# A change to a kernel

A Trainium2 kernel in Tile. Each change is traced through the code before it is run; then its result is given, and at the end why.

## The inputs

From the reference program:

~~~python
D_MODEL = 1024
BATCH = 1
SEQ = 1024
DEPTH = 1
GDN_HEADS = 4
GDN_DK = 128
GDN_DV = 128
GDN_CONV = 4
GDN_CHUNK = 64
NSA_HEADS = 8
NSA_KV_HEADS = 2
NSA_DH = 64
CMP_BLOCK = 32
CMP_STRIDE = 16
CMP_HIDDEN = 256
SEL_BLOCK = 64
SEL_TOPK = 16
SEL_Q_BLOCK = 64
WINDOW = 512
WIN_Q_BLOCK = 128
FORCE_SCORE = 1e9
D_FF = 2816
FFN_CONV = 3
DN_ALPHA = (2 * DEPTH) ** 0.25
DN_BETA = (8 * DEPTH) ** -0.25
LN_EPS = 1e-5
RMS_EPS = 1e-6
GDN_QK = GDN_HEADS * GDN_DK
GDN_VW = GDN_HEADS * GDN_DV
NSA_QW = NSA_HEADS * NSA_DH
NSA_KVW = NSA_KV_HEADS * NSA_DH
IN_SIZES = (GDN_QK, GDN_QK, GDN_VW, GDN_VW, GDN_HEADS, GDN_HEADS,
            NSA_QW, NSA_KVW, NSA_KVW, NSA_KVW, NSA_KVW, NSA_KVW, NSA_KVW, 3 * NSA_HEADS,
            2 * D_MODEL)
D_IN = sum(IN_SIZES)
IN_SPLIT = [int(v) for v in np.cumsum(IN_SIZES)[:-1]]
kernel_name = "hybrid_gdn_nsa_convffn_deepnorm"
~~~

The reference program's inputs, by name, type and shape:

~~~text
x: float32 [1, 1024, 1024]
w_in: float32 [1, 1024, 5408]
gdn_conv_w: float32 [1, 4, 1536]
gdn_a_log: float32 [1, 4]
gdn_dt_bias: float32 [1, 4]
gdn_norm_w: float32 [1, 128]
cmp_pos_k: float32 [1, 32, 64]
cmp_w1_k: float32 [1, 2048, 256]
cmp_w2_k: float32 [1, 256, 64]
cmp_pos_v: float32 [1, 32, 64]
cmp_w1_v: float32 [1, 2048, 256]
cmp_w2_v: float32 [1, 256, 64]
w_branch_gdn: float32 [1, 512, 1024]
w_branch_nsa: float32 [1, 512, 1024]
w_out: float32 [1, 1024, 1024]
ln1_g: float32 [1, 1024]
ln1_b: float32 [1, 1024]
w_up: float32 [1, 1024, 5632]
ffn_conv_w: float32 [1, 3, 5632]
w_down: float32 [1, 2816, 1024]
ln2_g: float32 [1, 1024]
ln2_b: float32 [1, 1024]
~~~

## The kernel

This version passes the check below. Parts that the changes do not touch are left out, as marked.

~~~python
import functools
import itertools
import math
from contextlib import ExitStack
import concourse.bass as bass
import concourse.tile as tile
from concourse import mybir
from concourse.masks import make_identity
from concourse._compat import with_exitstack
F32 = mybir.dt.float32
F32R = mybir.dt.float32r
BF = mybir.dt.bfloat16
I32 = mybir.dt.int32
AF = mybir.ActivationFunctionType
OP = mybir.AluOpType
AX = mybir.AxisListType
T = 1024
D = 1024
NT = T // 128
KT = D // 128
NFF = 2816 // 128
KD = NFF // 2
# ... lines 23 to 31 left out
PRE = [0.0, 0.07, 0.1, 0.14, 0.8] + [0.82 + 0.05 * i for i in range(8)]
SCAN = [1.2 + 0.085 * i for i in range(8)] + [1.88, 1.93, 1.99]
PAIRS = ["kq0", "vz0", "m", "kq1", "vz1", "m", "kq2", "vz2", "m", "m", "kq3", "vz3", "m", "m", "m", "m"]
SPAN = 9.0
class Node:
    def __init__(self, eng, dur, fn, deps, take, give, seq, lat, due, node, grow, prio):
        self.engs = eng if isinstance(eng, dict) else {eng: dur}
        self.fn, self.deps, self.take, self.give = fn, [d for d in deps if d is not None], list(take), list(give)
        self.seq, self.lat, self.due, self.node, self.grow, self.prio = seq, lat, due, node, grow, prio
        self.got, self.tok, self.eng, self.start, self.end, self.dur = {}, {}, None, None, None, min(self.engs.values())
    def emit(self):
        self.fn(self if self.node else self.eng)
class Plan:
    LAT = {"PE": .25, "A": .15, "V": .15, "G": .15, "S": 1.6, "X": 0}
    def __init__(self, engines):
        self.engines, self.nodes, self.pools = engines, [], {}
    def pool(self, name, n=0, tokens=None):
        self.pools[name] = list(tokens) if tokens is not None else [0] * n
    def add(self, eng, dur, fn, deps=(), take=(), give=(), seq=False, lat=None, due=None, node=False, grow=(), prio=0):
# ... lines 51 to 118 left out
HS = (slice(0, 512), slice(512, 1024))
ALPHA = 2.0 ** 0.25
BIG = 1e30
C_GQ, C_GK, C_GV, C_Z, C_BA, C_NQ = 0, 512, 1024, 1536, 2048, 2056
C_KC, C_VC, C_KS, C_VS, C_KW, C_VW, C_MIX = 2568, 2696, 2824, 2952, 3080, 3208, 3360
@with_exitstack
def hybrid_block_kernel(ctx: ExitStack, tc: tile.TileContext, x, w_in, gdn_conv_w, gdn_a_log,
# ... lines 126 to 129 left out
    PE, V, A, G = nc.tensor, nc.vector, nc.scalar, nc.gpsimd
    x2 = x[0]
    out2 = out[0]
    w_in, w_up, w_down, w_out = w_in[0], w_up[0], w_down[0], w_out[0]
    w_a, w_b = w_branch_gdn[0], w_branch_nsa[0]
# ... lines 135 to 141 stand in the diff
    pb_cm = ps_cm.enter_context(ExitStack())
    def banks(name, n):
        return pb_cm.enter_context(tc.tile_pool(name=name, bufs=n, space=bass.MemoryType.PSUM, reuse_waits="tile"))
    psb = banks("psb", 2)
    dram = ctx.enter_context(tc.tile_pool(name="dram", bufs=1, space=bass.MemoryType.DRAM))
    def big():
        return psb.tile([128, 1024], F32, name="big", tag="big")
    def one_bank():
        return psb.tile([128, 512], F32, name="bk", tag="bk")
    def sm():
        return pss.tile([128, 512], F32, name="sm", tag="sm")
    def wtile():
        return stream.tile([128, 1024], F32, name="w", tag="w")
    def htile(tag):
        return stream.tile([128, 1024], F32R, name=tag, tag=tag)
    def split(w, n=1024):
        wh, wl = htile("wh"), htile("wl")
        A.activation(wh[:, :n], w[:, :n], AF.Copy)
        G.tensor_tensor(wl[:, :n], w[:, :n], wh[:, :n].bitcast(F32), op=OP.subtract)
        return wh, wl
    def load_cols(w, c0, nk, n=128):
        t = wtile()
        nc.sync.dma_start(t[:, :nk * n].rearrange("p (k c) -> p k c", c=n),
                          w.rearrange("(k p) c -> p k c", p=128)[:, :, c0:c0 + n])
        return t
    def mm(o, a, b, start=True, stop=True):
        PE.matmul(o, a, b, start=start, stop=stop, skip_group_check=True)
    ident = const.tile([128, 128], F32, name="ident")
    make_identity(nc, ident)
    identr = const.tile([128, 128], F32R, name="identr")
    V.tensor_copy(identr, ident)
    def xblock(name, pool=S6):
        return pool.tile([128, 2, 4, 512], F32R, name=name, tag="s")
    XK = {(kh, hf): xblock(f"xK{kh}{hf}") for hf in range(2) for kh in range(2)}
    class Blocks:
        def __init__(self, p, hf):
            self.p, self.hf = "hl".index(p), hf
        def __getitem__(self, i):
            return XK[i[1] // 4, self.hf][i[0], self.p, i[1] % 4, i[2]]
    xT = {(p, hf): Blocks(p, hf) for hf in range(2) for p in "hl"}
    def row_bcast(src, n, name, pool=const, tag=None):
        t = pool.tile([128, n], F32, name=name, tag=tag or name)
        nc.sync.dma_start(t, bass.AP(tensor=src.tensor, offset=src.offset, ap=[[0, 128], [1, n]]))
        return t
    def asel(o, i, pattern, op, fill, base, cm):
        G.affine_select(out=o, in_=i, pattern=pattern, compare_op=op, fill=fill, base=base,
                        channel_multiplier=cm)
    S7_cm = ctx.enter_context(ExitStack())
    S7 = S7_cm.enter_context(tc.tile_pool(name="s7", bufs=1))
    gmask_cm = ctx.enter_context(ExitStack())
    gmask = gmask_cm.enter_context(tc.tile_pool(name="gmask", bufs=1))
# ... lines 193 to 200 left out
    for tt in range(2):
        load_x(tt)
    vw = []
    for k0, nk in ((0, 3), (3, 3), (6, 2)):
        w = wtile()
        wv = w[:, :nk * 288].rearrange("p (k c) -> p k c", c=288)
        wsrc = w_in.rearrange("(k p) c -> p k c", p=128)[:, k0:k0 + nk]
# ... lines 208 to 210 left out
        wh, wl = split(w, nk * 288)
        for k in range(nk):
            vw.append((wh[:, k * 288:(k + 1) * 288], wl[:, k * 288:(k + 1) * 288]))
    for tt in range(2, NT):
        load_x(tt)
    scr = xin.tile([128, 840], F32, name="scr")
    sp = scr[:, 0:256].rearrange("p (t c) -> p t c", t=NT)
    triu, ones = scr[:, 256:384], scr[:, 384:512]
    gct = stream.tile([32, 128], F32, name="gct", tag="wl")
    av, s0, s1, s2, s3, gg = (scr[:, 512 + 32 * i:544 + 32 * i].rearrange("p (t h) -> p t h", h=4) for i in range(6))
    alog, dtb = scr[:, 832:836], scr[:, 836:840]
    def turn_x(tt):
        ps = big()
        for k in range(KT):
            PE.transpose(ps[:, k * 128:(k + 1) * 128], xi[tt][:, k * 128:(k + 1) * 128], ident)
        psv = ps.rearrange("p (k c) -> p k c", k=KT)
        hf, o = tt // 4, (tt % 4) * 128
        for kh in range(2):
            b, p = XK[kh, hf][:, :, :, o:o + 128], psv[:, kh * 4:kh * 4 + 4]
            A.activation(b[:, 0], p, AF.Copy)
            V.tensor_tensor(b[:, 1], p, b[:, 0].bitcast(F32), op=OP.subtract)
    def v_group(tt):
        hf, o = tt // 4, (tt % 4) * 128
        ps = sm()[:, :288]
# ... lines 235 to 244 left out
    XS = {1: XK[0, 0], 2: XK[1, 0], 3: XK[1, 1], 6: xblock("xT2"), 7: xblock("xT3", S7)}
    def row_sums(tt):
        (a, b), (c, d) = [[xi[t][:, hs] for hs in HS] for t in (tt - 4, tt)]
        rows = {5: a, 6: d, 7: c, 4: b}
        for o, x, y in ((a, c, a), (c, d, c), (d, d, a), (b, d, b)):
            G.tensor_tensor(o, x, y, op=OP.subtract)
        return rows
    def turn_sum(n, tt, row):
        ps = sm()
        for k in range(4):
            PE.transpose(ps[:, k * 128:(k + 1) * 128], row[:, k * 128:(k + 1) * 128], ident)
        psv = ps.rearrange("p (k c) -> p k c", k=4)
# ... lines 257 to 262 stand in the diff
        turn_x(0)
        rows = {}
        for tt in range(NT):
            if tt + 1 < NT:
                turn_x(tt + 1)
# ... lines 268 to 271 left out
            if tt == 4:
                def chan_cols(src, taps, tiles, name):
# ... lines 274 to 281 left out
                gcw = chan_cols(gdn_conv_w[0], 4, 12, "gcw")
# ... lines 283 to 286 left out
                def pos_cols(src, name):
                    st = xin.tile([128, 1024], F32, name="st", tag="st", bufs=2)[:32, :128].rearrange("l (u d) -> l u d", u=2)
                    nc.sync.dma_start(st, bass.AP(tensor=src.tensor, offset=src.offset,
                                                  ap=[[64, 32], [0, 2], [1, 64]]))
                    ps = sm()
                    PE.transpose(ps[:, :32], st.rearrange("l u d -> l (u d)"), ident[:32, :32])
                    o = const.tile([128, 32], F32, name=name)
                    V.tensor_copy(o, ps[:, :32])
                    return o
                peT = {"k": pos_cols(cmp_pos_k, "pek"), "v": pos_cols(cmp_pos_v, "pev")}
            if tt >= 4:
# ... lines 298 to 310 stand in the diff
    asel(mdt, zero[:, :128], [[1, 128]], OP.is_ge, -BIG, 0, -1)
    mds = gmask.tile([128, 128], BF, name="mds")
    asel(mds, zero[:, :128], [[-1, 128]], OP.is_ge, BIG, -1, 1)
    levm = {}
    for b in (16, 32, 64):
        m = gmask.tile([128, 128], BF, name=f"lev{b}")
        V.memset(m, 0.0)
        mv = m.rearrange("p (n two b) -> p n two b", two=2, b=b)[:, :, 1, :]
# ... lines 319 to 337 left out
    V.tensor_scalar(gates, gates, 0.5, 0.5, op0=OP.mult, op1=OP.add)
    beta = ctile("beta", [NT, 4])
    A.activation(beta, sp[:, :, 24:28], AF.Tanh, scale=0.5)
    V.tensor_scalar(beta, beta, 0.5, 0.5, op0=OP.mult, op1=OP.add)
# ... lines 342 to 345 left out
    A.activation(s0, s0, AF.Exp, scale=-1.0)
    V.tensor_scalar(s1, s0, 1.0, None, op0=OP.add)
# ... lines 348 to 350 left out
    V.tensor_tensor(s2, s2, s3, op=OP.mult)
    V.tensor_scalar(s1, s1, 1.0, None, op0=OP.is_equal)
    V.tensor_tensor(s2, s2, s1, op=OP.add)
    V.tensor_tensor(s2, s2, s0, op=OP.mult)
    V.tensor_scalar(av, av, 0.0, None, op0=OP.max)
    V.tensor_tensor(s2, s2, av, op=OP.add)
# ... lines 357 to 359 left out
    gc = ctile("gc", [NT, 4])
# ... lines 361 to 363 left out
    ps = sm()
# ... lines 365 to 367 left out
    ps = sm()
# ... lines 369 to 372 left out
    ps = sm()
# ... lines 374 to 376 left out
    V.tensor_tensor(egd, plv, gc, op=OP.subtract)
# ... lines 378 to 382 left out
        G.tensor_tensor(o, i, mhalf.to_broadcast([128, n]), op=OP.pow)
    def half(ps, hf):
        return ps[hf] if isinstance(ps, tuple) else ps[:, HS[hf]]
    def chan_gen(ps, ws, xs):
        nk = len(ws)
        for hf in range(2):
# ... lines 389 to 394 left out
        for hf in range(2):
            for k in range(nk):
                mm(half(ps, hf), ws[k][1], xs["h", hf][:, k, :], False, k == nk - 1)
                yield
    def chan_mm(ps, ws, xs):
        for _ in chan_gen(ps, ws, xs):
            pass
    def ktiles(wh, wl, k0=0, k1=KT):
        return [(wh[:, k * 128:(k + 1) * 128], wl[:, k * 128:(k + 1) * 128]) for k in range(k0, k1)]
    def proj_gen(c0, use, halves=None):
        ws = ktiles(*split(load_cols(w_in, c0, KT)))
        ps = (halves(), halves()) if halves else big()
# ... lines 407 to 469 stand in the diff
            cs = slice(hf * 4, hf * 4 + 4)
# ... lines 471 to 483 stand in the diff
            V.tensor_scalar(ss[:, 0], ss[:, 0], 4e-6, None, op0=OP.add)
            rsqrt(rr[:, 0], ss[:, 0], 4)
            V.tensor_tensor(bv, rr[:, 0], beta[:, cs, h], op=OP.mult)
            V.scalar_tensor_tensor(bp, bv, -1.0, rr[:, 0], op0=OP.mult, op1=OP.mult)
            V.tensor_tensor(nb, bp, egc[:, cs, h], op=OP.mult)
            V.tensor_scalar(bv, bv, 0.5, None, op0=OP.mult)
            gr = g5("tmp", 3)
# ... lines 491 to 506 stand in the diff
            for c in range(4):
                mm(kk[:, csl[c]], kT[:, tsl[c]], kT[:, tsl[c]])
            Am = g5("Am", 1)
            for c in range(4):
                V.scalar_tensor_tensor(Am[:, c], kk[:, csl[c]], bp[:, c:c + 1], dS[:, c],
# ... lines 512 to 514 left out
            AB = gp.tile([32, 16, 16], F32, name="AB", tag="AB", bufs=1)
            nc.sync.dma_start(AB, diag_blocks(ai))
            XB = gp.tile([32, 16, 16], F32, name="XB", tag="XB", bufs=1)
# ... lines 518 to 539 left out
            Z = g5("Z")
# ... lines 541 to 557 left out
            kq = sm()
            for c in range(4):
                mm(kq[:, csl[c]], kT[:, tsl[c]], qT[:, tsl[c]])
            qk = g5("qk")
            V.tensor_tensor(qk, v4(kq), dT, op=OP.mult)
            kb = g5("tmp", 3)
            kd = kt
            for c in range(4):
                A.activation(kb[:, c], kt[:, c], AF.Copy, scale=nb[:, c:c + 1])
                A.activation(kd[:, c], kd[:, c], AF.Copy, scale=egd[:, hf * 4 + c, h:h + 1])
            yield
            vT = acts[2, h]
            ps = sm()
# ... lines 571 to 577 stand in the diff
                for c in range(4):
                    mm(ps[:, csl[c]], Am[:, c, :], Z[:, c, :])
                Y = g5("Y", 1)
                V.tensor_tensor(Y, v4(ps), levm[b][:, None, :].to_broadcast([128, 4, 128]), op=OP.mult)
                yield
                ps = sm()
                for c in range(4):
                    mm(ps[:, csl[c]], X[:, c, :], Y[:, c, :])
                V.tensor_tensor(Z, v4(ps), Z, op=OP.add)
                if b < 64:
                    X = g5("X", 1)
# ... lines 589 to 604 left out
        def scan(h, hf, st):
            Z, vb, kc, qk, qd, kd, rr, rq2 = st[hf]
            S = st.get("S")
            o = sm()
            for c in range(4):
# ... lines 610 to 629 left out
                if S is not None:
                    mm(o[:, csl[c]], qd[:, c, :], S, False, True)
                if not lastc:
                    S = Sn
                yield
            st["S"] = S
            sq = g5("tmp", 3)
            A.activation(sq, v4(o), AF.Square)
            ms = small.tile([128, 2, 4], F32, name="ms", tag="ms")
            V.reduce_sum(ms[:, 0], sq, axis=AX.X)
            V.tensor_tensor(ms[:, 0], ms[:, 0], rq2, op=OP.mult)
            V.tensor_scalar(ms[:, 0], ms[:, 0], 1e-6, None, op0=OP.add)
# ... lines 642 to 648 stand in the diff
            yield
            ps = sm()
            for c in range(4):
                PE.transpose(ps[:, csl[c]], os_[:, c, :], ident)
            V.scalar_tensor_tensor(zt, ps, nwh, zt, op0=OP.mult, op1=OP.mult)
# ... lines 654 to 776 stand in the diff
                    next(fg, None)
                    done += 1
                next(g, None)
            for _ in fg:
                pass
    gmask_cm.close()
    S7_cm.close()
    S2a = ctx.enter_context(tc.tile_pool(name="s2a", bufs=2))
    S2b_cm = ctx.enter_context(ExitStack())
    S2b = S2b_cm.enter_context(tc.tile_pool(name="s2b", bufs=2))
    cp_cm = ctx.enter_context(ExitStack())
    cp = cp_cm.enter_context(tc.tile_pool(name="cp", bufs=1))
    kC = cp.tile([128, 2, 2, 64], F32R, name="kC")
    vC = cp.tile([128, 2, 2, 64], F32R, name="vC")
    qS = [S2a.tile([128, 4, T], F32R, name="qS0", tag="s")]
    def q_tile(m, halves=None):
        def use(ps):
            for e in range(2):
                hd = m * 2 + e
                a, b = slice(e * 64, e * 64 + 64), slice(64 - e * 64, 128 - e * 64)
                for hs, p in zip(HS, ps) if halves else ((slice(0, T), ps),):
                    q = qS[hd // 4][:, hd % 4, hs]
                    A.activation(q[a], p[a], AF.Copy, scale=0.125)
                    V.scalar_tensor_tensor(q[b], p[a], 0.125, q[a].bitcast(F32), op0=OP.mult, op1=OP.subtract)
        return proj_gen(C_NQ + m * 128, use, halves)
# ... lines 802 to 812 left out
    def comp_a(kind, st):
        CT = S2b.tile([128, 2, 16, 128], F32R, name=f"C{kind}", tag="s")
        st["C"] = CT
        def use(ps):
            pe = peT[kind]
            for a in range(2):
# ... lines 819 to 824 left out
                for g in range(2):
                    pv = pe[g * 64:(g + 1) * 64].rearrange("p (a l e) -> p a e l", a=2, e=2)
                    for i, p in enumerate(parts):
                        src = p[g * 64:(g + 1) * 64].rearrange("p (n l e) -> p e l n", l=8, e=2)
# ... lines 829 to 838 left out
    def comp_b(kind, w1, w2, st):
# ... lines 840 to 843 left out
        for l4 in range(4):
# ... lines 845 to 847 left out
            wh, wl = split(w)
            for l in range(4):
                ll = l4 * 4 + l
                ws = slice(l * 256, (l + 1) * 256)
# ... lines 852 to 861 left out
        V.tensor_scalar(t, t, 0.044715, 1.0, op0=OP.mult, op1=OP.add)
        V.tensor_tensor(t, hid, t, op=OP.mult)
        A.activation(t, t, AF.Tanh, scale=math.sqrt(2.0 / math.pi))
        V.scalar_tensor_tensor(t, t, 1.0, hid, op0=OP.add, op1=OP.mult)
# ... lines 866 to 872 left out
        A.activation(hT, tp, AF.Copy, scale=0.5)
        for _ in range(CY):
# ... lines 875 to 898 left out
        for _ in main:
            for _ in range(ratio):
                next(side, None)
        for _ in side:
# ... lines 903 to 910 left out
    with tc.manual_schedule(engines=MS):
# ... lines 912 to 914 left out
        def new_k():
            kS.append(S2b.tile([128, 2, 2, T], F32R, name=f"kS{len(kS)}", tag="s"))
        def new_q():
            qS.append(S2a.tile([128, 4, T], F32R, name="qS1", tag="s"))
        along(q_tile(0, sm), iter(()))
        pb_cm.close()
        psb = banks("psb2", 2)
# ... lines 922 to 939 left out
    def scale(p, r):
# ... lines 941 to 958 left out
            P = stream.tile([128, 4, 256], F32, name=f"P{b}", tag=("wh", "wl")[b])
# ... lines 960 to 1002 left out
        V.reduce_max(nm, csv, axis=AX.X, negate=True)
# ... lines 1004 to 1014 left out
    def pv_steps(s):
# ... lines 1016 to 1023 left out
        def fin():
            o = s["o"]
            m, e = slice(g * 64, g * 64 + 64), slice(64 - g * 64, 128 - g * 64)
            tmp = s["P"].rearrange("p b r c -> p b (r c)")[m, 2, :] if (t, g) == (0, 1) else wtile()[m, :512]
# ... lines 1028 to 1030 left out
        def prod(i, vv, parts):
            if i == 0:
                s["o"] = sm()
            for k, p in enumerate(parts):
                last = i == len(todo) - 1 and k == len(parts) - 1
# ... lines 1036 to 1042 left out
            x = htile(("wh", "wl")[i % 2])
# ... lines 1044 to 1051 left out
        steps = []
# ... lines 1053 to 1068 left out
    def down_sums():
        if held:
            b, k, cs = held.pop()
# ... lines 1072 to 1076 left out
        if summed:
            k, c = divmod(summed.pop(0), 2)
            cs = slice(c * 256, c * 256 + 256)
            b = wtile().rearrange("p (b c) -> p b c", b=4)
            for r in range(2):
                src = w_down[(k + KD * r) * 128:(k + KD * r + 1) * 128, :].rearrange("p (h c) -> p h c", h=2)
# ... lines 1083 to 1098 left out
        for hf, hs in enumerate(HS):
# ... lines 1100 to 1108 left out
        for hf, hs in enumerate(HS):
# ... lines 1110 to 1114 left out
        wh, wl = htile("wh"), htile("wl")
# ... lines 1116 to 1132 left out
        pairs, n0 = pv_steps(s)
# ... lines 1134 to 1210 left out
        for _ in range(Y1):
# ... lines 1212 to 1215 left out
        for _ in y0:
            pass
        mT = {}
        for hf in range(2):
# ... lines 1220 to 1252 left out
    for tt in range(NT):
# ... lines 1254 to 1257 left out
    XB = {}
# ... lines 1259 to 1261 left out
        hf, o = tt // 4, (tt % 4) * 128
# ... lines 1263 to 1272 left out
        for tt in range(NT):
# ... lines 1274 to 1278 left out
    for n, (q, hf) in {1: ("h", 0), 2: ("l", 0), 6: ("h", 1), 7: ("l", 1)}.items():
        XB[n] = mT[q, hf].rearrange("p (i k) c -> p i k c", i=2)
    for n in (3, 5):
        XB[n] = S2a.tile([128, 2, 4, 512], F32R, name=f"xb{n}", tag="s")
# ... lines 1283 to 1290 left out
        for i, hs in enumerate(HS):
# ... lines 1292 to 1301 left out
        A.activation(o, h, AF.Identity, scale=ag[:, 3:4], bias=ag[:, 4:5])
# ... lines 1303 to 1335 left out
                a = P.add("G", 1.25, lambda _, hs=hs: G.tensor_tensor(h[:, hs], h[:, hs], l1g[:, hs], op=OP.mult), [z])
                outs.append(P.add("G", 1.25, lambda _, hs=hs: G.tensor_tensor(h[:, hs], h[:, hs], l1b[:, hs], op=OP.add), [a]))
# ... lines 1338 to 1359 left out
    for tt in ORDER:
# ... lines 1361 to 1367 left out
    first = {}
# ... lines 1369 to 1376 left out
        add = functools.partial(P.add, prio=-12)
# ... lines 1378 to 1397 left out
        D3 = add("V", .6, lambda _: V.tensor_tensor(t3(), p22(), t3(), op=OP.subtract), [A1])
# ... lines 1399 to 1401 left out
        D5 = add("V", .6, lambda _: V.tensor_tensor(p22(), p22(), t4(), op=OP.subtract), [A3, L3, D3])
        H6 = add("A", .5, hi(6, tt, p22), [D5])
        D6 = add("V", .6, lambda _: V.tensor_tensor(t4(), p22(), xpart(2, 0, tt).bitcast(F32), op=OP.subtract),
                   [D5, f2])
        L5 = add("V", .6, lo(5, tt, p12), [H5, A3], give=[(t, "bank")])
        L6 = add("V", .6, lo(6, tt, p22), [H6, D6], give=[(t, "bank")])
        G2 = add({"G": 1.25, "V": .65}, None, lambda e: e.tensor_tensor(
            t4(), t4(), xpart(2, 1, tt).bitcast(F32), op=OP.subtract), [D6])
# ... lines 1410 to 1418 left out
    for tt in range(4):
        turn_first(tt)
    for tt in range(4, NT):
# ... lines 1422 to 1439 left out
    chain = {"make": None, "prod": None, "sum": None}
    W = {}
    def make(f, n, src, deps, give=()):
        fast = {"G": 1.25, "V": .65} if FORD.index(f) < 3 else "G"
        def h_(node):
            tag = node.tok["ring"]
            p = ff() if tag == "ws" else stream
            node.tile = p.tile([128, 2, 512], F32R, name="wb", tag=tag, bufs=4 if tag == "ws" else 3)
            copy(node.tile[:, 0], src())
        H = P.add("A", .53, h_, deps + [chain["make"]], take=["ring"], node=True)
        chain["make"] = H
        def l_(e):
            e.tensor_tensor(H.tile[:, 1], src(), H.tile[:, 0].bitcast(F32), op=OP.subtract)
        L = P.add(fast, 1.25, l_, [H], give=list(give))
        W[f, n] = (H, L)
        return L
# ... lines 1456 to 1472 left out
    class Group:
        def __init__(self, i, f):
            self.i, self.f, self.n, self.t = i, f, {}, {}
        def weights(self, part):
# ... lines 1477 to 1499 left out
            self.s2 = P.add(e, 1.25, s2, [self.s1] + wait, take=["tmp"], node=True)
# ... lines 1501 to 1549 left out
                u_("u2", lambda: V.tensor_tensor(t["u2"], t["b"], t["u1"], op=OP.add), "V", .6, [p, N["u1"]],
                   [(N["u1"], "u")])
            elif n == 7:
                u_("u3", lambda: V.tensor_tensor(t["u3"], t["c"], t["u2"], op=OP.add), "V", .6, [p, N["u2"]])
# ... lines 1554 to 1562 left out
                c21 = P.add("V", .6, lambda _: V.tensor_tensor(t["b"], t["u3"], t["b"], op=OP.subtract), [p, N["u3"]],
                            give=[(N["u3"], "u")])
# ... lines 1565 to 1569 left out
                c12 = P.add("V", .6, lambda _: V.tensor_tensor(t["d"], t["d"], t["u2"], op=OP.add), [p, N["u2"]],
                            give=[(N["u2"], "u")])
# ... lines 1572 to 1653 left out
        def load(node):
            tag = node.tok["raw"]
            t = node.tile = (ff() if tag in ("wx", "ws") else stream).tile([128, 1024], F32, name=tag, tag=tag,
                                                                           bufs={"wx": 1, "ws": 4}.get(tag, 3))
            nc.sync.dma_start(t[:, :512], gdr[b, k][:, HS[ah]])
            src = w_down[(k + KD * up) * 128:(k + KD * up + 1) * 128, :] if r is None else wsum[r][k]
            nc.sync.dma_start(t[:, 512:], src[:, HS[wh_]])
# ... lines 1661 to 1683 left out
        head, tail = n in (1, 6, 7, 5, 4), n in (2, 6, 7, 4, 3)
# ... lines 1685 to 1707 left out
    def vop(d, fn, deps, give=()):
        return P.add("V", d, fn, deps, give=list(give), due=(4.0,) if give else None)
    def addrow(t, h, src, scale, deps, give=()):
# ... lines 1711 to 1730 left out
        for h, hs in enumerate(HS):
# ... lines 1732 to 1738 left out
            y = P.add("V" if (t, h) == (3, 1) else "G", 1.25, lambda e, h=h, hs=hs: e.tensor_tensor(
                hrest(t)[:, hs], hrest(t)[:, hs], l2[2 + h], op=OP.add), [y, bet[h]])
            P.add("S", 1.0, lambda _, hs=hs: nc.sync.dma_start(out2[t * 128:(t + 1) * 128, hs], hrest(t)[:, hs]), [y], lat=2.0,
                  due=(25.0 if t >= 4 else 4.0,))
    bank = lambda b, t: (lambda: dbank[b][t])
# ... lines 1744 to 1747 left out
    u2 = [vop(.62, lambda _, t=t: V.tensor_tensor(blk(0, t), dbank["b"][t], blk(0, t), op=OP.add), [DN[6], c1[t]],
              [(DN[6, "head"], "bank")]) for t in range(4)]
# ... lines 1750 to 1753 left out
    u3 = [vop(.62, lambda _, t=t: V.tensor_tensor(blk(1, t), dbank["b"][t], blk(0, t), op=OP.add), [DN[7], u2[t]],
              [(DN[7, "head"], "bank")]) for t in range(4)]
# ... lines 1756 to 1780 left out
def kernel(**inputs):
# ... lines 1782 to 1788 left out
    for name in _INS:
        a = _np.ascontiguousarray(inputs[name])
        arrays[f"in_{name}_dram"] = a
        args.append(nc.dram_tensor(f"in_{name}_dram", a.shape, _mybir.dt.from_np(a.dtype), kind="ExternalInput").ap())
    for i, (shape, dtype) in enumerate(_OUTS):
        dt = _mybir.dt.from_np(_np.dtype(dtype))
        args.append(nc.dram_tensor(f"out_{i}_dram", shape, dt, kind="ExternalOutput").ap())
# ... lines 1796 to 1799 left out
~~~

## The check

Each version is built for the chip and then run in the instruction-level simulator with its race detector on. The run must end, and the outputs must be finite and agree with the reference within bounds. A version can fail by a data race, a semaphore race, a deadlock, NaN or inf, wrong values, a read of memory that it has not written, or a refusal by the build. The simulator fills memory that was never written with NaN and refuses most reads of bytes that still belong to an earlier tile. Tile gives a tile its slot at its first write; tiles of one tag take their slots in the order in which the code first writes them, while other ready work may be reordered; a deadlock over slots is found when the kernel is built.

## Change 1, to the kernel above

~~~diff
--- before.py
+++ after.py
@@ -135,7 +135,6 @@
     const = ctx.enter_context(tc.tile_pool(name="const", bufs=1))
     stream = ctx.enter_context(tc.tile_pool(name="stream", bufs=3))
     small = ctx.enter_context(tc.tile_pool(name="small", bufs=2))
-    small.tile([128, 8], F32, name="pad", tag="pad", bufs=1)
     S6 = ctx.enter_context(tc.tile_pool(name="s6", bufs=6))
     ps_cm = ctx.enter_context(ExitStack())
     pss = ps_cm.enter_context(tc.tile_pool(name="pss", bufs=4, space=bass.MemoryType.PSUM))
@@ -257,6 +256,151 @@
         r = XS[n][:, :, :, (tt % 4) * 128:(tt % 4) * 128 + 128]
         A.activation(r[:, 0], psv, AF.Copy)
         V.tensor_tensor(r[:, 1], psv, r[:, 0].bitcast(F32), op=OP.subtract)
+    gAd = [dram.tile([128, T], F32, name=f"gAd{j}") for j in range(4)]
+    zd = [dram.tile([128, T], F32, name=f"zd{j}") for j in range(4)]
+    sig = [dram.tile([128, T], F32, name=f"sig{j}") for j in range(16)]
+    def th_():
+        return gp.tile([128, 512], F32, name="th", tag="th", bufs=2)
+    class ZUse:
+        def __init__(self, j):
+            self.j = j
+        def __call__(self, half, ps):
+            th = th_()
+            A.activation(th, ps, AF.Tanh, scale=0.5)
+            V.scalar_tensor_tensor(th, th, 1.0, ps, op0=OP.add, op1=OP.mult)
+            nc.sync.dma_start(zd[self.j][:, HS[half]], th)
+    class MixUse(ZUse):
+        def __call__(self, half, ps):
+            th = th_()
+            A.activation(th, ps, AF.Tanh, scale=0.5)
+            nc.sync.dma_start(sig[self.j][:, HS[half]], th)
+    acts = {}
+    class ActUse:
+        def __init__(self, i, h):
+            self.key, self.j, self.acc, self.first = (i, h), 4 * i + h, None, None
+        def __call__(self, half, ps):
+            j = self.j
+            if self.acc is None:
+                self.acc = acts[self.key] = gp.tile([128, T], F32, name="sil", tag="sil", bufs=3)
+                self.first = half
+            acc = self.acc
+            o = half * 512
+            A.activation(acc[:, HS[half]], ps, AF.Copy, scale=gcw[:, 3, j:j + 1])
+            for n in (1, 2, 3):
+                V.scalar_tensor_tensor(acc[:, o + n:o + 512], ps[:, :512 - n], gcw[:, 3 - n, j:j + 1],
+                                       acc[:, o + n:o + 512], op0=OP.mult, op1=OP.add)
+            if half == 0 and self.first == 0:
+                self.tail = small.tile([128, 4], F32, name="tail", tag="tail")
+                A.activation(self.tail[:, 0:3], ps[:, 509:512], AF.Copy)
+            if half != self.first:
+                t = self.tail[:, 0:3] if half else ps[:, 509:512]
+                for n in (1, 2, 3):
+                    V.scalar_tensor_tensor(acc[:, 512:512 + n], t[:, 3 - n:], gcw[:, 3 - n, j:j + 1],
+                                           acc[:, 512:512 + n], op0=OP.mult, op1=OP.add)
+            for i in [0] * (half == 0) + [1] * (half != self.first):
+                th, hs = ps if i == half else th_(), HS[i]
+                A.activation(th, acc[:, hs], AF.Tanh, scale=0.5)
+                V.scalar_tensor_tensor(acc[:, hs], th, 1.0, acc[:, hs], op0=OP.add, op1=OP.mult)
+    mixes = iter(range(16))
+    PCOL = (C_GQ, C_GK, C_GV)
+    def pair_of(name):
+        if name == "m":
+            a, b = next(mixes), next(mixes)
+            return (C_MIX + a * 128, MixUse(a)), (C_MIX + b * 128, MixUse(b))
+        h = int(name[2])
+        if name[:2] == "kq":
+            return (C_GK + h * 128, ActUse(1, h)), (C_GQ + h * 128, ActUse(0, h))
+        return (C_GV + h * 128, ActUse(2, h)), (C_Z + h * 128, ZUse(h))
+    PORD = (1, 6, 2, 7, 5, 4, 3)
+    class Seven:
+        def __init__(self, pairs):
+            self.pairs = pairs
+            self.raws = [wtile() for _ in range(3)]
+            self.ring = [htile("wh") for _ in range(3)] + [htile("wl") for _ in range(2)]
+            self.uu = stream.tile([128, 1024], F32, name="uu", tag="wl")
+            self.s = S7.tile([128, 512], F32, name="ws", tag="ws")
+            self.banks = [one_bank() for _ in range(4)]
+            self.w = {}
+            self.loaded = 0
+            self.made = 0
+        def load(self, upto):
+            while self.loaded < min(upto, 2 * len(self.pairs)):
+                g, i = divmod(self.loaded, 2)
+                t = self.raws[self.loaded % 3]
+                nc.sync.dma_start(t.rearrange("p (k c) -> p k c", c=128), w_in.rearrange(
+                    "(k p) c -> p k c", p=128)[:, :, self.pairs[g][i][0]:self.pairs[g][i][0] + 128])
+                self.loaded += 1
+        def make(self):
+            g, i = divmod(self.made, 7)
+            if g >= len(self.pairs):
+                return
+            n = PORD[i]
+            r = [self.raws[(2 * g + i) % 3] for i in range(2)]
+            (A11, A12), (A21, A22) = ((x[:, HS[0]], x[:, HS[1]]) for x in r)
+            sub = functools.partial(G.tensor_tensor, op=OP.subtract)
+            if n == 1:
+                self.load(2 * g + 1)
+                src = A11
+            elif n == 6:
+                self.load(2 * g + 2)
+                G.tensor_tensor(self.s, A21, A22, op=OP.add)
+                sub(A21, A11, A21)
+                sub(A11, self.s, A11)
+                src = A11
+            elif n == 7:
+                src = A21
+            elif n == 5:
+                src = self.s
+            elif n == 2:
+                src = A12
+                self.load(2 * g + 3)
+            elif n == 4:
+                src = A22
+            else:
+                sub(A11, A12, A11)
+                src = A11
+            t = self.ring[self.made % 5]
+            A.activation(t[:, :512], src, AF.Copy)
+            sub(t[:, 512:], src, t[:, :512].bitcast(F32))
+            self.w[g, n] = t
+            self.made += 1
+            if n == 3:
+                self.load(2 * g + 4)
+        def steps(self):
+            u2, u3 = self.uu[:, HS[0]], self.uu[:, HS[1]]
+            for _ in range(4):
+                self.make()
+            for g, ((_, one), (_, two)) in enumerate(self.pairs):
+                a, b, c, d = (self.banks[i] for i in ((0, 2, 1, 3) if g % 2 else range(4)))
+                bank = {1: a, 2: a, 6: b, 4: b, 7: c, 5: d, 3: d}
+                for n in PORD:
+                    self.make()
+                    w, o, x = self.w[g, n], bank[n], XS[n]
+                    first, last = n not in (2, 3), n not in (1, 5)
+                    ops = [(w[:, k * 128:k * 128 + 128], x[:, p, k]) for k in range(4) for p in range(2)]
+                    ops += [(w[:, 512 + k * 128:640 + k * 128], x[:, 0, k]) for k in range(4)]
+                    for i, (l, r) in enumerate(ops):
+                        mm(o, l, r, first and i == 0, last and i == 11)
+                        if i < 11:
+                            yield
+                    if n == 1:
+                        A.activation(u2, a, AF.Copy)
+                    elif n == 6:
+                        V.tensor_tensor(u2, b, u2, op=OP.add)
+                    elif n == 7:
+                        V.tensor_tensor(u3, c, u2, op=OP.add)
+                    elif n == 5:
+                        V.tensor_tensor(c, d, u3, op=OP.add)
+                        two(1, c)
+                    elif n == 2:
+                        one(0, a)
+                    elif n == 4:
+                        V.tensor_tensor(b, u3, b, op=OP.subtract)
+                        two(0, b)
+                    else:
+                        V.tensor_tensor(d, d, u2, op=OP.add)
+                        one(1, d)
+                    yield
     vsp = dram.tile([128, 4096], F32, name="vsp")
     xsp = dram.tile([128, 4096], F32, name="xsp")
     with tc.manual_schedule(engines=MS):
@@ -298,13 +442,26 @@
                 rows[tt] = row_sums(tt)
             if tt == NT - 1:
                 nc.sync.dma_start(xsp, XK[0, 1].rearrange("p i k c -> p (i k c)").bitcast(F32))
-            for t in {5: (4,), 6: (5,), 7: (6, 7)}.get(tt, ()):
+            if tt in (5, 6):
                 for n in (6, 7):
-                    turn_sum(n, t, rows[t][n])
-        for n, name in ((4, "xT4"), (5, "xT1")):
-            XS[n] = xblock(name)
-            for t in range(4, NT):
+                    turn_sum(n, tt - 1, rows[tt - 1][n])
+        pb_cm.close()
+        psb = banks("psbk", 4)
+        XS[4], XS[5] = xblock("xT4"), xblock("xT1")
+        seven = Seven([pair_of(n) for n in PAIRS])
+        kc_ps = []
+        def chain():
+            yield from seven.steps()
+            XK[0, 1] = xblock("xK01b")
+            nc.sync.dma_start(XK[0, 1].rearrange("p i k c -> p (i k c)").bitcast(F32), xsp)
+            yield from proj_gen(C_KC, kc_ps.append, one_bank)
+        fg = chain()
+        for turns, products in (((6, 6), (6, 7)), 12), (((7, 6), (7, 7), (4, 4)), 12), (
+                ((4, 5), (4, 6), (4, 7), (5, 4)), 11), (((5, 5), (5, 6), (5, 7)), 0):
+            for n, t in turns:
                 turn_sum(n, t, rows[t][n])
+            for _ in range(products):
+                next(fg)
     V.memset(ones, 1.0)
     asel(triu, ones, [[1, 128]], OP.is_ge, 0.0, 0, -1)
     mdt = gmask.tile([128, 128], BF, name="mdt")
@@ -407,63 +564,16 @@
         yield from chan_gen(ps, ws, xT)
         use(ps)
     xin_cm.close()
-    pb_cm.close()
-    psb = banks("psbk", 4)
-    gAd = [dram.tile([128, T], F32, name=f"gAd{j}") for j in range(4)]
-    zd = [dram.tile([128, T], F32, name=f"zd{j}") for j in range(4)]
     summed, held = list(range(2 * KD)), []
     wsum = [[dram.tile([128, D], F32, name=f"wsum{r}_{k}") for k in range(KD)] for r in range(2)]
-    sig = [dram.tile([128, T], F32, name=f"sig{j}") for j in range(16)]
     gd = tc.tile_pool(name="gdn", bufs=2, reuse_waits="tile")
     with gd as gp:
-        def th_():
-            return gp.tile([128, 512], F32, name="th", tag="th", bufs=2)
         def g5(tag, bufs=2):
             return gp.tile([128, 4, 128], F32, name=tag, tag=tag, bufs=bufs)
         def bc(col):
             return col[:, :, None].to_broadcast([128, 4, 128])
         def v4(ps):
             return ps.rearrange("p (c i) -> p c i", c=4)
-        class ZUse:
-            def __init__(self, j):
-                self.j = j
-            def __call__(self, half, ps):
-                th = th_()
-                A.activation(th, ps, AF.Tanh, scale=0.5)
-                V.scalar_tensor_tensor(th, th, 1.0, ps, op0=OP.add, op1=OP.mult)
-                nc.sync.dma_start(zd[self.j][:, HS[half]], th)
-        class MixUse(ZUse):
-            def __call__(self, half, ps):
-                th = th_()
-                A.activation(th, ps, AF.Tanh, scale=0.5)
-                nc.sync.dma_start(sig[self.j][:, HS[half]], th)
-        acts = {}
-        class ActUse:
-            def __init__(self, i, h):
-                self.key, self.j, self.acc, self.first = (i, h), 4 * i + h, None, None
-            def __call__(self, half, ps):
-                j = self.j
-                if self.acc is None:
-                    self.acc = acts[self.key] = gp.tile([128, T], F32, name="sil", tag="sil", bufs=3)
-                    self.first = half
-                acc = self.acc
-                o = half * 512
-                A.activation(acc[:, HS[half]], ps, AF.Copy, scale=gcw[:, 3, j:j + 1])
-                for n in (1, 2, 3):
-                    V.scalar_tensor_tensor(acc[:, o + n:o + 512], ps[:, :512 - n], gcw[:, 3 - n, j:j + 1],
-                                           acc[:, o + n:o + 512], op0=OP.mult, op1=OP.add)
-                if half == 0 and self.first == 0:
-                    self.tail = small.tile([128, 4], F32, name="tail", tag="tail")
-                    A.activation(self.tail[:, 0:3], ps[:, 509:512], AF.Copy)
-                if half != self.first:
-                    t = self.tail[:, 0:3] if half else ps[:, 509:512]
-                    for n in (1, 2, 3):
-                        V.scalar_tensor_tensor(acc[:, 512:512 + n], t[:, 3 - n:], gcw[:, 3 - n, j:j + 1],
-                                               acc[:, 512:512 + n], op0=OP.mult, op1=OP.add)
-                for i in [0] * (half == 0) + [1] * (half != self.first):
-                    th, hs = ps if i == half else th_(), HS[i]
-                    A.activation(th, acc[:, hs], AF.Tanh, scale=0.5)
-                    V.scalar_tensor_tensor(acc[:, hs], th, 1.0, acc[:, hs], op0=OP.add, op1=OP.mult)
         csl = [slice(c * 128, (c + 1) * 128) for c in range(4)]
         def pre(h, hf, st):
             qT, kT = acts[0, h], acts[1, h]
@@ -471,13 +581,14 @@
             tsl = [slice((hf * 4 + c) * 128, (hf * 4 + c + 1) * 128) for c in range(4)]
             ss = small.tile([128, 2, 4], F32, name="ss", tag="ss")
             rr = small.tile([128, 2, 4], F32, name="rr", tag="rr")
-            sc = small.tile([128, 4, 4], F32, name="sc", tag="sc")
+            sc = small.tile([128, 5, 4], F32, name="sc", tag="sc")
+            V.tensor_scalar(sc[:, 4], gc[:, cs, h], -1.0, None, op0=OP.mult)
             bv, bp, nb, rq2 = sc[:, 0], sc[:, 1], sc[:, 2], sc[:, 3]
             kt = g5("kt")
             ps = sm()
             for c in range(4):
                 PE.transpose(ps[:, csl[c]], kT[:, tsl[c]], ident)
-            V.tensor_copy(kt, v4(ps))
+            A.activation(kt, v4(ps), AF.Copy)
             sq = g5("tmp", 3)
             A.activation(sq, v4(ps), AF.Square)
             V.reduce_sum(ss[:, 0], sq, axis=AX.X)
@@ -491,16 +602,11 @@
             nc.sync.dma_start(gr, bass.AP(tensor=gcd.tensor, offset=gcd.offset + (hf * 16 + h) * 128,
                                           ap=[[0, 128], [512, 4], [1, 128]]))
             yield
-            dS = g5("tmp", 3)
-            for c in range(4):
-                V.scalar_tensor_tensor(dS[:, c], gr[:, c], gc[:, hf * 4 + c, h:h + 1], mds,
-                                       op0=OP.subtract, op1=OP.add)
-            A.activation(dS, dS, AF.Exp, scale=-1.0)
-            dT = g5("tmp", 3)
-            for c in range(4):
-                V.scalar_tensor_tensor(dT[:, c], gr[:, c], gc[:, hf * 4 + c, h:h + 1], mdt,
-                                       op0=OP.subtract, op1=OP.add)
-            A.activation(dT, dT, AF.Exp)
+            dS, dT = g5("tmp", 3), g5("tmp", 3)
+            for d, m, sign, col in ((dS, mds, -1.0, gc[:, cs, h]), (dT, mdt, 1.0, sc[:, 4])):
+                G.tensor_tensor(d, gr, m[:, None, :].to_broadcast([128, 4, 128]), op=OP.add)
+                for c in range(4):
+                    A.activation(d[:, c], d[:, c], AF.Exp, scale=sign, bias=col[:, c:c + 1])
             A.activation(gr, gr, AF.Exp)
             eg = gr
             kk = sm()
@@ -571,7 +677,8 @@
             for c in range(4):
                 PE.transpose(ps[:, csl[c]], vT[:, tsl[c]], ident)
             vb = g5("vb", 1)
-            V.tensor_tensor(vb, v4(ps), bc(bv), op=OP.mult)
+            for c in range(4):
+                A.activation(vb[:, c], ps[:, csl[c]], AF.Copy, scale=bv[:, c:c + 1])
             yield
             for b in (16, 32, 64):
                 ps = sm()
@@ -642,7 +749,8 @@
             rsqrt(ms[:, 1], ms[:, 0], 4)
             V.tensor_tensor(ms[:, 1], ms[:, 1], rr[:, 1], op=OP.mult)
             os_ = g5("tmp", 3)
-            V.tensor_tensor(os_, v4(o), bc(ms[:, 1]), op=OP.mult)
+            for c in range(4):
+                A.activation(os_[:, c], o[:, csl[c]], AF.Copy, scale=ms[:, 1, c:c + 1])
             yield
             zt = gp.tile([128, 512], F32, name="zt", tag="th", bufs=2)
             nc.sync.dma_start(zt, zd[h][:, HS[hf]])
@@ -654,123 +762,16 @@
             nc.sync.dma_start(gAd[h][:, HS[hf]], zt)
             yield
         F = functools.partial
-        mixes = iter(range(16))
-        PCOL = (C_GQ, C_GK, C_GV)
-        def pair_of(name):
-            if name == "m":
-                a, b = next(mixes), next(mixes)
-                return (C_MIX + a * 128, MixUse(a)), (C_MIX + b * 128, MixUse(b))
-            h = int(name[2])
-            if name[:2] == "kq":
-                return (C_GK + h * 128, ActUse(1, h)), (C_GQ + h * 128, ActUse(0, h))
-            return (C_GV + h * 128, ActUse(2, h)), (C_Z + h * 128, ZUse(h))
-        PORD = (1, 6, 2, 7, 5, 4, 3)
-        class Seven:
-            def __init__(self, pairs):
-                self.pairs = pairs
-                self.raws = [wtile() for _ in range(3)]
-                self.ring = [htile("wh") for _ in range(3)] + [htile("wl") for _ in range(2)]
-                self.uu = stream.tile([128, 1024], F32, name="uu", tag="wl")
-                self.s = S7.tile([128, 512], F32, name="ws", tag="ws")
-                self.banks = [one_bank() for _ in range(4)]
-                self.w = {}
-                self.loaded = 0
-                self.made = 0
-            def load(self, upto):
-                while self.loaded < min(upto, 2 * len(self.pairs)):
-                    g, i = divmod(self.loaded, 2)
-                    t = self.raws[self.loaded % 3]
-                    nc.sync.dma_start(t.rearrange("p (k c) -> p k c", c=128), w_in.rearrange(
-                        "(k p) c -> p k c", p=128)[:, :, self.pairs[g][i][0]:self.pairs[g][i][0] + 128])
-                    self.loaded += 1
-            def make(self):
-                g, i = divmod(self.made, 7)
-                if g >= len(self.pairs):
-                    return
-                n = PORD[i]
-                r = [self.raws[(2 * g + i) % 3] for i in range(2)]
-                (A11, A12), (A21, A22) = ((x[:, HS[0]], x[:, HS[1]]) for x in r)
-                sub = functools.partial(G.tensor_tensor, op=OP.subtract)
-                if n == 1:
-                    self.load(2 * g + 1)
-                    src = A11
-                elif n == 6:
-                    self.load(2 * g + 2)
-                    G.tensor_tensor(self.s, A21, A22, op=OP.add)
-                    sub(A21, A11, A21)
-                    sub(A11, self.s, A11)
-                    src = A11
-                elif n == 7:
-                    src = A21
-                elif n == 5:
-                    src = self.s
-                elif n == 2:
-                    src = A12
-                    self.load(2 * g + 3)
-                elif n == 4:
-                    src = A22
-                else:
-                    sub(A11, A12, A11)
-                    src = A11
-                t = self.ring[self.made % 5]
-                A.activation(t[:, :512], src, AF.Copy)
-                sub(t[:, 512:], src, t[:, :512].bitcast(F32))
-                self.w[g, n] = t
-                self.made += 1
-                if n == 3:
-                    self.load(2 * g + 4)
-            def steps(self):
-                u2, u3 = self.uu[:, HS[0]], self.uu[:, HS[1]]
-                for _ in range(4):
-                    self.make()
-                for g, ((_, one), (_, two)) in enumerate(self.pairs):
-                    a, b, c, d = (self.banks[i] for i in ((0, 2, 1, 3) if g % 2 else range(4)))
-                    bank = {1: a, 2: a, 6: b, 4: b, 7: c, 5: d, 3: d}
-                    for n in PORD:
-                        self.make()
-                        w, o, x = self.w[g, n], bank[n], XS[n]
-                        first, last = n not in (2, 3), n not in (1, 5)
-                        ops = [(w[:, k * 128:k * 128 + 128], x[:, p, k]) for k in range(4) for p in range(2)]
-                        ops += [(w[:, 512 + k * 128:640 + k * 128], x[:, 0, k]) for k in range(4)]
-                        for i, (l, r) in enumerate(ops):
-                            mm(o, l, r, first and i == 0, last and i == 11)
-                            if i < 11:
-                                yield
-                        if n == 1:
-                            A.activation(u2, a, AF.Copy)
-                        elif n == 6:
-                            V.tensor_tensor(u2, b, u2, op=OP.add)
-                        elif n == 7:
-                            V.tensor_tensor(u3, c, u2, op=OP.add)
-                        elif n == 5:
-                            V.tensor_tensor(c, d, u3, op=OP.add)
-                            two(1, c)
-                        elif n == 2:
-                            one(0, a)
-                        elif n == 4:
-                            V.tensor_tensor(b, u3, b, op=OP.subtract)
-                            two(0, b)
-                        else:
-                            V.tensor_tensor(d, d, u2, op=OP.add)
-                            one(1, d)
-                        yield
         with tc.manual_schedule(engines=MS):
-            seven = Seven([pair_of(n) for n in PAIRS])
-            kc_ps = []
-            def chain():
-                yield from seven.steps()
-                XK[0, 1] = xblock("xK01b")
-                nc.sync.dma_start(XK[0, 1].rearrange("p i k c -> p (i k c)").bitcast(F32), xsp)
-                yield from proj_gen(C_KC, kc_ps.append, one_bank)
             ev = []
             for n in range(8):
                 h, hf = divmod(n, 2)
                 st = {} if hf == 0 else st
                 p, q = pre(h, hf, st), scan(h, hf, st)
-                ev += [(n + x, n, p) for x in PRE] + [(n + x, n, q) for x in SCAN]
+                ev += [(n + x + (0.12 if n == 0 and x < 0.5 else 0), n, p) for x in PRE] + [(n + x, n, q) for x in SCAN]
             ev.sort(key=lambda e: e[:2])
-            fg, done = chain(), 0
-            for _ in range(84):
+            done = 0
+            for _ in range(84 - 35):
                 next(fg)
             for x, _, g in ev:
                 while done < x * (84 * len(PAIRS) - 84 + 48) / SPAN:
~~~

### Trace

1. Hunks in order.
 - `small`: the `pad` tile (32 B) goes.
 - The definitions of `gAd`, `zd`, `sig`, `th_`, `ZUse`, `MixUse`, `ActUse`, `pair_of` and `Seven` move up, before `gp` exists.
 - The first `manual_schedule` block now closes `pb_cm`, opens `psbk` (4 banks), builds `Seven` on stream tags `w`, `wh`, `wl` and S7 tag `ws`, and runs 12+12+11 steps of `chain()` between the `turn_sum` calls.
 - The old copies and the old bank switch go.
 - `sc` grows to `[128, 5, 4]` and gains a -gc column. `kt` moves to A.
 - `dS`/`dT` become a G add plus Exp with bias.
 - `vb` and `os_` move to A with a per-partition scale.
 - The `PRE` events with n == 0 and x < 0.5 shift by 0.12, and the opening loop runs `84 - 35` steps.

2. Space in `small`: `pad` gave back 32 B. `sc` goes from 64 to 80 B in 2 bufs, which is +32 B. The net is zero before any padding, so nothing grows here. `pad` was never written, so no reader loses it.

3. Is `gp` used before `with gd as gp`? It is reached only through `one`/`two`. In `steps`, each product yields 11 times inside the matmul loop and once after the post-processing, so 12 per product.
 - Steps 1-12: n=1, ending in `A.activation(u2, a, AF.Copy)`.
 - Steps 13-24: n=6, ending in `V.tensor_tensor(u2, b, u2, ...)`.
 - Steps 25-35: n=2, matmuls i=0..10. Matmul 11 and `one(0, a)` belong to step 36.
 So `one` first runs inside the gdn block, with `gp` bound. `gcw` is bound at tt == 4. The remaining 84-35=49 steps finish group 0. This closes.

4. Are the `XS` blocks complete when read? The loop at tt 5 and 6 turns (6,4),(7,4),(6,5),(7,5). Then (6,6),(6,7) complete `XS[6]` before product n=1, which reads `XS[1]` = `XK[0, 0]`. Product n=6 follows, reading the finished `XS[6]`. n=2 reads `XK[1, 0]`. `XS[7]` is done in the second turn group, `XS[4]` in the third and `XS[5]` in the fourth, all before n=7 at step 37. First-write order in S6 is xT4 at (4,4), then xT1 at (5,4). They are the seventh and eighth tiles over 6 slots, and one of the slots they take is that of `XK[0, 1]`, last read by the `xsp` DMA, which is earlier in the code. This closes.

5. PSUM: `pss` holds 4 banks. `psb` had 2 tiles of 2 banks, and `psbk` has 4 of one, so the total stays 8. The last `big()` in the block is in `turn_x(7)`, before `pb_cm.close()`. `turn_sum` uses `sm()`. The printed lines up to the gdn block also use `sm()`. This closes for what is printed.

6. Decay: old dS = exp(-(gr - gc + mds)). New dS = exp(-(gr + mds) + gc), with bias `gc[:, cs, h]`. dT = exp((gr + mdt) - gc), with `sc[:, 4]` = -gc. On unmasked entries the mask is 0, and masked ones give exp(-1e30) = 0. The G add reads SBUF only, as the Trainium skill's PSUM page requires of GpSimd. The A ops reading `ps` and `o` are legal PSUM reads, and ACTIVATE computes func(scale*in+bias) with `[128,1]` operands. The values agree.

7. Stream slots, with three per tag. `Seven` calls `htile("wh")` three times, `htile("wl")` twice, and takes `uu` under tag `wl`. How many are written within the 35 steps? `make()` runs 4 times, then once each at n=1, n=6 and n=2, so 7 times. Makes 0..4 write ring[0..4], hence both `wl` ring tiles (makes 3 and 4). Makes 5 and 6 rewrite ring[0] and ring[1]. `uu` is written after n=1. All three `wl` slots then belong to ring[3], ring[4] and `uu`. The earlier `wl` tiles are the three from `split` held in `vw`, whose `v_group` readers come before, so these three slots can be obtained.

8. When are those three released? ring[3] is read as the weights of make 3 (n=7, at step 37) and rewritten at make 8, 13 and on through the 16 groups. `uu` is used by every group. Their last accesses lie near the end of `seven.steps()`, in the gdn block's `manual_schedule`. None can be released at the end of the first block.

9. Does anything else want a `wl` slot between the two blocks? An unchanged line does: `gct = stream.tile([32, 128], F32, name="gct", tag="wl")`. The call itself takes no slot; its first write does. Its writing line is left out. Its shape and name fit gc transposed: `pre` reads `gcd` at `(hf * 16 + h) * 128` with `[512, 4]`, which is 32 rows of 128 indexed t*4+h. `gc` itself is created by `gc = ctile("gc", [NT, 4])` after the first block, from `s2` and `av`. A transposed copy of it can only be written after that line, and so after the first block.

10. Could `gct` be written before the `Seven` tiles? Tiles of one tag are first written in code order, and the code now writes ring[3], ring[4] and `uu` in the first block. Before the change `Seven` was built in the gdn block, after `gct` had been written and sent out, so the slot was free again. The move reverses that order: `gct` is now a fourth live `wl` tile over three slots.

11. Could the chain run ahead and release one? The last access of ring[3], ring[4] or `uu` is in the late groups. By then the event loop has interleaved `pre(0, 0)`, whose `gr` DMA reads `gcd`. Both `chain` and `pre` emit into the same manually ordered PE stream: matmuls of later groups stand behind the `Am`/`Z` matmuls, which use `dS` made from `gr`. So `gct` waits for a `wl` release, that release waits for late groups, those wait behind `pre`, and `pre` waits for `gcd`, filled from `gct`. That is a cycle, with no schedule that avoids it.

12. Remaining places. `w` and `wh` are likewise fully held (3 raws, loaded by `load(3)` at make 2; 3 `wh`), but no printed line between the blocks asks for either. `ws` in S7 and the `zd`/`sig` DRAM tiles only move earlier. `th_` keeps its tag and bufs. The pieces of `vb` and `os_` cover c=0..3 fully. The S7 and xin overlap cannot be totalled from the printed lines.

13. Weighing: the arithmetic, the step counts, the banks and the `XS` order all close. The `wl` tag does not: four tiles must be live over three slots, in an order the code fixes. Among the links not printed are the line that writes `gct` and the one that fills `gcd` from it, inferred from its shape and from `gcd`. The forecast is a deadlock over slots, found when the kernel is built.

Verdict before the run: it deadlocks (chance of passing: 14 in 100).

### Result

The version deadlocked.

~~~text
DeadlockException: Deadlock detected!
Tile w_4824 (needed by I-4825, InstDMACopy from kernel.py::163) is waiting for a slot of tag 'w' (without tag= or offset=, a tile's tag is its name) of pool 'stream' (bufs=3); all of that tag's slots are held by w_590, w_591, w_592.
Tile xK01b_4822 (needed by I-4823, InstDMACopy from kernel.py::456) is waiting for a slot of tag 's' of pool 's6' (bufs=6); all of that tag's slots are held by xK00_82, xK10_83, xK11_85, xT1_589, xT2_140, xT4_588.
Tile sc_1823 (needed by I-1824, InstTensorScalarPtr from kernel.py::585) is waiting for a slot of tag 'sc' (without tag= or offset=, a tile's tag is its name) of pool 'small' (bufs=2); all of that tag's slots are held by sc_1341, sc_978.
Tile gct_139 (needed by I-814, InstTensorCopy from kernel.py::527) is waiting for a slot of tag 'wl' of pool 'stream' (bufs=3); all of that tag's slots are held by uu_598, wl_596, wl_597.
Tile XB_1414 (needed by I-1416, InstMemset from kernel.py::626) is waiting for a slot of tag 'XB' (without tag= or offset=, a tile's tag is its name) of pool 'gdn' (bufs=1); all of that tag's slots are held by XB_1039.
Tile sm_1253 (needed by I-1254, InstMatmult from kernel.py::678) is waiting for a slot of tag 'sm' (without tag= or offset=, a tile's tag is its name) of pool 'pss' (bufs=4); all of that tag's slots are held by sm_1026, sm_1086, sm_1117, sm_812.
If the tiles on a line above must be live at the same time, raise bufs= for their tag or give some of them another tag.
  line 1797, in kernel: with _tile.TileContext(nc, schedule_with_timeline_sim=True) as tc:
~~~

## Trying a fix

Steps 7 to 11 found it: gct_139's first write, I-814, waits for a `wl` slot behind uu_598, wl_596 and wl_597. `gct` needs a slot outside the rings of `Seven`; the `st` tag of `xin`, idle after `pos_cols`, supplies one without growing a pool.

~~~diff
--- before.py
+++ after.py
@@ -216,5 +216,5 @@
     sp = scr[:, 0:256].rearrange("p (t c) -> p t c", t=NT)
     triu, ones = scr[:, 256:384], scr[:, 384:512]
-    gct = stream.tile([32, 128], F32, name="gct", tag="wl")
+    gct = xin.tile([32, 128], F32, name="gct", tag="st", bufs=2)
     av, s0, s1, s2, s3, gg = (scr[:, 512 + 32 * i:544 + 32 * i].rearrange("p (t h) -> p t h", h=4) for i in range(6))
     alog, dtb = scr[:, 832:836], scr[:, 836:840]
~~~

The `st` tiles of `pos_cols` are last read by a transpose in the first block, so `gct` gets a slot and `pre` its `gcd`. The slot exceeds 512 bytes, so no total grows. The risk is a left-out use of `gct` after `xin_cm.close()`, or a fault that the deadlock hid in the moved chain; `scr` already lives in `xin` until the same point, which favours a pass. Chance of passing: 77 in 100.

The patched version passed the check.

The pass confirms that `gct` no longer waits behind the `wl` tiles and that the `st` slot serves it, though the patched version was not run on a chip. The patch cures the fault for the check and keeps the whole change. The left-out lines use `gct` only before `xin_cm.close()`. No other printed line needs the same repair.

## Why change 1 failed

The rule that decides is the stated one on slots: a tile gets its slot at its first write, and tiles of one tag are first written in code order. Before the change, `Seven` was built only in the gdn block, so its `wl` tiles came after `gct` in that order and `gct` could give its slot back first.

On a chip. The build stops while the instructions are being ordered, so no program exists and nothing reaches a chip.

The trace in hindsight. The forecast was right. Steps 7 to 11 decided it. Step 9 inferred from shape and from `gcd` where `gct` is written; I-814 confirms that a copy is its first write. The path from `gct` through `gcd` to `gr` in step 11 still rests on left-out lines. Step 7's conclusion that the older `wl` tiles from `split` leave their slots is borne out by the list of holders. So is step 4's point that `XK[0, 1]` gives up its slot: xT1_589 holds an `s6` slot and no xK01 tile is among the holders. The points on banks, decay values and `sc` were not run to an output in the failing version, but the patched version keeps those lines and passed the check. Step 2's "so nothing grows here" is false: SBUF tiles are padded to 32 bytes per partition, so each of the two `sc` slots grows from 64 to 96 bytes while `pad` gave back 32, and `small` needs 32 bytes more per partition. The patched version, which keeps that growth, was built, so the space suffices.

To carry over. When long-lived tiles of a shared tag are first written earlier than before, list every other tile of that tag whose first write now falls between their first and last use, and check that it still gets a slot without waiting on work that depends on it.
